# A change to a kernel

A Trainium2 kernel in raw Bass. Each change is traced through the code before it is run; then its result is given, and at the end why.

## The inputs

From the reference program:

~~~python
D_MODEL = 2048
BATCH = 1
SEQ = 256
DEPTH = 1
EPS = 1e-6
ROPE_THETA = 10000.0
Q_BLOCK = 128
MLA_HEADS = 8
MLA_Q_RANK = 768
MLA_KV_RANK = 512
MLA_NOPE = 128
MLA_ROPE = 64
MLA_V = 128
MLA_QK = MLA_NOPE + MLA_ROPE
DIFF_HEADS = 8
DIFF_HD = 64
DIFF_VD = 2 * DIFF_HD
PEER_HEADS = 8
PEER_NKEYS = 128
PEER_EXPERTS = PEER_NKEYS * PEER_NKEYS
PEER_QDIM = 256
PEER_HALF = PEER_QDIM // 2
PEER_TOPK = 16
PEER_CHUNK = 128
OFF_CQ = 0
OFF_CKV = OFF_CQ + MLA_Q_RANK
OFF_KR = OFF_CKV + MLA_KV_RANK
OFF_DQ = OFF_KR + MLA_ROPE
OFF_DK = OFF_DQ + DIFF_HEADS * 2 * DIFF_HD
OFF_DV = OFF_DK + DIFF_HEADS * 2 * DIFF_HD
OFF_GATE = OFF_DV + DIFF_HEADS * DIFF_VD
IN_COLS = OFF_GATE + 2 * D_MODEL
DEPTH_2 = 2
RET_HEADS = 4
RET_HEAD_DIM = D_MODEL // 2 // RET_HEADS
RET_WIDTH = RET_HEADS * RET_HEAD_DIM
CONV_WIDTH = D_MODEL - RET_WIDTH
CONV_K = 3
RET_CHUNK = 128
EVEN_IN = 4 * RET_WIDTH + 4 * CONV_WIDTH
ATTN_HEAD_DIM = 64
ATTN_Q_HEADS = D_MODEL // ATTN_HEAD_DIM
WINDOW = 128
def setup_inputs(seed=0):
    out = dict(first_inputs(seed))
    for name, value in second_inputs(seed + 1).items():
        if name != "x":
            out[name + "_2"] = value
    return out
def setup_inputs(seed=0):
    import zlib
    import numpy as np
    out = dict(_drawn_inputs(seed))
    spreads = {}
    factors = {'b_gate': 4.206,
     'g_cq': 5.305,
     'g_ckv': 3.95,
     'od_norm_w_2': 8.0,
     'od_q_norm_w_2': 8.0,
     'od_k_norm_w_2': 8.0,
     'od_sinks_2': 56.242}
    for name, (base, spread) in spreads.items():
        noise = np.random.default_rng([zlib.crc32(name.encode()), seed]).standard_normal(out[name].shape)
        drawn = base * np.exp(spread * noise) if base else spread * noise
        out[name] = __import__('jax').numpy.asarray(drawn.astype(out[name].dtype))
    for name, factor in factors.items():
        out[name] = (out[name] * factor).astype(out[name].dtype)
    return out
~~~

## The kernel

This version passes the check below. Parts that the changes do not touch are left out, as marked.

~~~python
from contextlib import ExitStack
import concourse.bass as bass
from concourse import mybir
import numpy as np
P = 128
T = 256
D = 2048
F32, F32R, U32 = mybir.dt.float32, mybir.dt.float32r, mybir.dt.uint32
ALU, ACT, AX = mybir.AluOpType, mybir.ActivationFunctionType, mybir.AxisListType
EPS = 1e-6
RAW_SLOTS = 4
DEEP_FROM = {4: 4, 5: 5, 6: 72, 7: 73}
DEEP_TILE = 33
SPLIT_SLOTS = 2
BLOCK = 1024
# ... lines 16 to 27 left out
STREAM = [("w_narrow", 8), ("w_att", 64), ("w_gate", 64), ("w_uq", 9), ("w_ukv", 8), ("w_ob", 16), ("w_oa", 16),
          ("w_out", 32), ("w_qp", 32), ("w_u", 256), ("w_v", 256), ("w_ein", 128), ("w_eout", 32),
          ("w_oin", 72), ("w_oout", 32)]
FIRST = {}
_n = 0
for _name, _count in STREAM:
    FIRST[_name] = _n
# ... lines 35 to 39 left out
N_EXPERT_TILES = 128
# ... lines 41 to 52 left out
N_CELLS = 128 * 128 * DENSE
# ... lines 54 to 63 left out
def row_slots():
    last = {s: -1 for s in range(ROW_SLOTS)}
    slots, uses, before = [], [], []
    count = [0] * (ROW_SLOTS + len(ROW_FROM))
    for m in range(TAIL_PARTS):
        last.update({n: -1 for n, first in ROW_FROM.items() if first == m})
# ... lines 70 to 82 left out
QP_BANKS = [(0, 1, 6, 7), (2, 3, 4, 5)]
LATE = {"merged": {2: 6, 3: 7}, "h2": {1: 6, 2: 7}, "even": {3: 2, 4: 3}, "h4": {1: 6, 2: 7}, "o3": {3: 6, 4: 7}}
def raw_slots():
    last = {s: None for s in range(RAW_SLOTS)}
    order, slots, uses, before = None, [], [], []
    count = [0] * (RAW_SLOTS + len(DEEP_FROM))
    for g in range(N_BLOCKS):
        v = g - FIRST["w_v"]
        if v < 0:
            s = g % RAW_SLOTS
        elif v < 2 * N_EXPERT_TILES:
            last.update({n: None for n, first in DEEP_FROM.items() if first == v})
            s = min(last, key=lambda n: -1 if last[n] is None else last[n])
        else:
            order = order or sorted(range(RAW_SLOTS), key=lambda n: last[n])
            s = order[(g - FIRST["w_ein"]) % RAW_SLOTS]
# ... lines 99 to 107 left out
def qp_tile(k):
    return 2 * HOME_QP[k // 2] + k % 2
FIRST_CHUNK = {}
_n = 0
for _name, _ in STREAM:
    FIRST_CHUNK[_name] = _n
    _n += GEMMS[_name][0] if _name in GEMMS else (N_EXPERT_TILES if _name == "w_u" else 0)
# ... lines 115 to 120 left out
def build(nc, a, out, x2_dram, gates_dram):
    with ExitStack() as ctx:
        def sb(name, cols, dt=F32):
            return ctx.enter_context(nc.sbuf_tensor(name, [P, cols], dt))
        def sem(name):
            return ctx.enter_context(nc.semaphore(name))
# ... lines 127 to 132 left out
        hi = [sb(f"hi{s}", BLOCK, F32R) for s in range(SPLIT_SLOTS)]
        lo = [sb(f"lo{s}", BLOCK, F32R) for s in range(SPLIT_SLOTS)]
# ... lines 135 to 139 left out
        xt_t = sb("xt", 32 * T, F32R)
        xt = xt_t[:, :].rearrange("p (k w t) -> p k w t", k=16, w=2)
        xt_hi, xt_lo = xt[:, :, 0], xt[:, :, 1]
# ... lines 143 to 194 left out
        S_D = [at(82.5 + 1.625 * k, 386) for k in range(3)]
# ... lines 196 to 201 left out
        REP = at(17, 2, P)
        QPT = at(50.5, 16, T)
# ... lines 204 to 227 left out
        ACC = at(96, D)
        ROWS = [at(104 + 4 * k, BLOCK) for k in range(ROW_SLOTS)] + [at(4 * k, BLOCK) for k in range(len(ROW_FROM))]
        TAIL_W = at(120, TAIL_STEPS)
        TAIL_A = at(120.25, TAIL_STEPS)
        TAIL_CELL = at(120.5, TAIL_STEPS).bitcast(U32)
        TAIL_ROW = [at(120.75 + 0.25 * k, TAIL_STEPS).bitcast(U32) for k in range(2)]
        CELL_F, ROW_F = at(122, P), at(122.5, P)
        ROW_F2 = at(123, P)
        STAGE = [at(126 + 0.5 * k, 2, TAIL) for k in range(2)]
        raw = [v[:, :] for v in raw] + [at(122, BLOCK), at(116, BLOCK), at(16, BLOCK), at(20, BLOCK)]
        SHIFTED = at(40, D)
        X3 = at(0, 2, D)
        P2 = at(16, 2, 8192)
        T2 = at(80, 16, T)
        H2 = at(24, 2, D)
        DECAY = at(96, RH, 384)
        COS2, SIN2 = at(102, 2, 128), at(103, 2, 128)
        GATE_IN = [at(104 + 3 * k, GATE_GROUP, DENSE) for k in range(EARLY_SLOTS)]
        gate_slots = xt_t[:, 0:GATE_SLOTS * GATE_GROUP * DENSE].bitcast(F32)\
            .rearrange("p (s g t) -> p s g t", s=GATE_SLOTS, g=GATE_GROUP)
        GATE_IN += [gate_slots[:, k] for k in range(GATE_SLOTS)]
        ST = [at(104 + 1.5 * k, 384) for k in range(2)]
        O2 = at(107, 2, 1024)
        SCR2 = at(115, 2048)
        G_FINAL = at(115, 2048)
        JUNK_E = at(64, 2, D)
        ZT = at(16, 8, T + 2)
        CONVW = at(123, 3, 8)
        P3 = at(16, 2, 4608)
        T3 = at(52, 20, T)
        K3 = at(72, 2, 512)
        QN, KN, SINKS = at(76, 64), at(76.25, 64), at(76.5, 32)
        COS3, SIN3 = at(76.75, 2, 64), at(77.25, 2, 64)
        BAND = at(78, 384)
        SQ3, ROT3 = at(80, 2, 512), at(84, 2, 512)
        KZ3 = at(88, AKV, 2, T)
        S_3 = [at(114 + 1.625 * k, 386) for k in range(3)]
        PT_3 = [at(119 + 1.5 * k, 384) for k in range(2)]
        COSQ, SINQ = at(122, 2, 64), at(122.5, 2, 64)
        COSK, SINK = at(123, 2, 64), at(123.5, 2, 64)
        SS3 = sb("ss3", 72)
        RT3 = sb("rt3", 72)
        RS3 = sb("rs3", 72)
        ss3, rt3, rs3 = [v[:, :].rearrange("p (t n) -> p t n", t=2) for v in (SS3, RT3, RS3)]
        O3 = at(98, 2, D)
        JUNK3 = at(52, 2, W)
        bank = [ctx.enter_context(nc.psum_tensor(f"bank{b}", [P, 512], F32)) for b in range(8)]
        x_in = [sem(f"x_in{q}") for q in range(5)]
        gains_turned = sem("gains_turned")
        gains_ready = sem("gains_ready")
        squared = sem("squared")
        x3_in = sem("x3_in")
        u_sum = sem("u_sum")
        raw_loaded = [sem(f"raw_loaded{s}") for s in range(RAW_SLOTS + len(DEEP_FROM))]
# ... lines 282 to 287 stand in the diff
        turn_out = sem("turn_out")
        side = [sem(f"side{k}") for k in range(12)]
        dve_step = sem("dve_step")
        act_step = sem("act_step")
        norm_in = sem("norm_in")
        norm_root = sem("norm_root")
        tm_ready = sem("tm_ready")
        region_free = sem("region_free")
        act_in = sem("act_in")
        act_out = sem("act_out")
        x2_saved = sem("x2_saved")
        out_saved = sem("out_saved")
        att = [{n: sem(f"att{k}_{n}") for n in ("scores", "masked", "exp", "turned", "taken", "pv", "out")}
               for k in range(3)]
        mixed = sem("mixed")
        score_mm = sem("score_mm")
        qpt_out = sem("qpt_out")
        rstd_turned = sem("rstd_turned")
        rstd_taken = sem("rstd_taken")
        low_out = sem("low_out")
        score_out = sem("score_out")
        zero_ready = sem("zero_ready")
        gates_zeroed = sem("gates_zeroed")
        routed = sem("routed")
        added = sem("added")
        scattered = sem("scattered")
        gates_in = [sem(f"gates_in{g}") for g in range(EARLY_SLOTS + GATE_SLOTS)]
        gated = sem("gated")
        tail_indexed = sem("tail_indexed")
        tail_saved = [sem(f"tail_saved{s}") for s in range(2)]
        acc_zeroed = sem("acc_zeroed")
        acc_in = sem("acc_in")
        rows_in = [sem(f"rows_in{s}") for s in range(ROW_SLOTS + len(ROW_FROM))]
        rows_used = sem("rows_used")
        elems_in = [sem(f"elems_in{s}") for s in range(TAIL_STEPS // TAIL_BATCH)]
        weighed = sem("weighed")
        shifted = sem("shifted")
        tail_part = sem("tail_part")
        whi_ready = sem("whi_ready")
        wlo_ready = sem("wlo_ready")
        ret_mm = sem("ret_mm")
        sq_ready = sem("sq_ready")
        qk_turned = sem("qk_turned")
        qk_taken = sem("qk_taken")
        ret_s = sem("ret_s")
        ret_o = sem("ret_o")
        ret_out = sem("ret_out")
        conv_ready = sem("conv_ready")
        conv_hi = sem("conv_hi")
        conv_lo = sem("conv_lo")
        gain_in = sem("gain_in")
        last_out = sem("last_out")
        def gate_slot(n):
            return n % EARLY_SLOTS if n < EARLY_GROUPS else EARLY_SLOTS + (n - EARLY_GROUPS) % GATE_SLOTS
# ... lines 342 to 345 left out
        def _(sp):
            def load(name, b, i, per):
                g = FIRST[name] + b
                width = a[name].shape[2]
                if i is None:
                    if RAW_LAST[g] is not None:
                        sp.wait_ge(lo_ready, 2 * (RAW_LAST[g] + 1))
                    src = a[name][b]
                else:
                    sp.wait_ge(lo_ready, i * (2 * per) + 2 * (RAW_LAST[g] + 1))
                    src = a[name][i * per + b]
                sp.dma_start(raw[RAW_SLOT[g]][:, 0:width], src).then_inc(raw_loaded[RAW_SLOT[g]], 16)
            def load_oin(b):
                g = FIRST["w_oin"] + b
                nb = GEMMS["w_oin"][1]
                sp.wait_ge(lo_ready, 2 * (RAW_LAST[g] + 1))
                sp.dma_start(raw[RAW_SLOT[g]][:, :], a["w_oin"][OIN_ORDER[b // nb] * nb + b % nb])\
                  .then_inc(raw_loaded[RAW_SLOT[g]], 16)
            def load_v(b, src):
                g = FIRST["w_v"] + b
                sp.wait_ge(lo_ready, 2 * (RAW_LAST[g] + 1))
                sp.dma_start(raw[RAW_SLOT[g]][:, :], a["w_v"][src]).then_inc(raw_loaded[RAW_SLOT[g]], 16)
            def load_eout(b):
                g = FIRST["w_eout"] + b
                nb = GEMMS["w_eout"][1]
                sp.wait_ge(lo_ready, 2 * (RAW_LAST[g] + 1))
                sp.dma_start(raw[RAW_SLOT[g]][:, :], a["w_eout"][b // nb * nb + (b + nb // 2) % nb])\
                  .then_inc(raw_loaded[RAW_SLOT[g]], 16)
            def load_x(q, part=0, parts=1):
                n = W // parts
                s = slice(q * W + part * n, q * W + part * n + n)
                sp.dma_start(X[:, :, s], a["x"].rearrange("(t p) d -> p t d", p=P)[:, :, s])\
                  .then_inc(x_in[4 if part else q], 16)
            def store(c):
                s = slice(c * W, c * W + W)
# ... lines 381 to 389 left out
            for name, n in STREAM:
# ... lines 391 to 398 left out
                if name == "w_v":
                    for b in range(n - 4):
# ... lines 401 to 404 left out
                        if b == DEEP_FROM[6]:
                            sp.wait_ge(block_used, 2 * (FIRST["w_v"] + 2 * DEEP_TILE))
# ... lines 407 to 434 left out
        def _(gp):
# ... lines 436 to 450 left out
            gp.wait_ge(block_used, 2 * 12)
# ... lines 452 to 454 left out
            for c in range(12):
                gp.wait_ge(block_used, 2 * (24 + 6 * c))
# ... lines 457 to 477 left out
            expert_rows = a["w_v"].rearrange("b p c -> (b p) c")
            all_cells = scratch.rearrange("(n one) -> n one", one=1)
            def take_rows(m):
                i, part = divmod(m, 2)
                if m == ROW_FROM[3]:
                    gp.wait_ge(block_used, 2 * (FIRST["w_v"] + 2 * ROW_TILE))
# ... lines 484 to 492 left out
            tiles = scratch[0:N_CELLS].rearrange("(p j t) -> p j t", j=N_EXPERT_TILES, p=P)
            def take_gates(n):
                if n == EARLY_GROUPS:
                    gp.wait_ge(block_used, 2 * FIRST["w_v"])
# ... lines 497 to 500 left out
                gp.dma_start(GATE_IN[gate_slot(n)], tiles[:, GATE_GROUP * n:GATE_GROUP * n + GATE_GROUP])\
# ... lines 502 to 517 left out
            for m in range(ROW_SLOTS, TAIL_PARTS):
# ... lines 519 to 526 left out
                if m >= X2_FROM and m % 4 == 0 and n_x2 < 8:
                    c, t = divmod(n_x2, 2)
                    w = slice(c * W, c * W + W)
                    if n_x2 == 0:
                        gp.wait_ge(block_used, 2 * (FIRST["w_v"] + 2 * 54))
# ... lines 532 to 535 left out
            gp.wait_ge(block_used, 2 * FIRST["w_ein"])
# ... lines 537 to 555 left out
        def diff_unit(u):
            h, rows = u // 2, slice(64 * (u % 2), 64 * (u % 2) + 64)
# ... lines 558 to 567 left out
        ATT = [dict(units=[mla_unit(h) for h in range(H)], scale=MLA_SCALE, mask=CAUSAL, S=S_1, PT=PT_1,
# ... lines 569 to 605 left out
        def _(pe):
            turns = Count()
            ready = Count()
            def turn_pair(pair):
# ... lines 610 to 613 left out
                for k, tile in enumerate(pair):
                    for t in range(2):
                        mm = pe.transpose(dst[:, k * T + t * P:k * T + t * P + P], tile[t], ident[:, :])
                mm.then_inc(turned, 1)
            def gemm_chunk(name, c, i, body, width=W, beside=None, slot=0, first_wait=None, feed=None):
# ... lines 619 to 622 left out
                elif g >= 2:
                    pe.wait_ge(chunk_out, g - 1)
                for q in range(nb):
                    b = FIRST[name] + c * nb + q
# ... lines 627 to 630 left out
                    h_, l_ = hi[b % SPLIT_SLOTS], lo[b % SPLIT_SLOTS]
                    for kk in range(2):
                        there = 2 * b + kk + 1 if i is None else i * (2 * body * nb) + (2 * b + kk + 1)
                        k = 2 * home(name, q) + kk
                        s = slice(kk * width, kk * width + width)
                        first, last = q == 0 and kk == 0, q == nb - 1 and kk == 1
# ... lines 637 to 639 left out
                        pe.wait_ge(hi_ready, there)
                        for t in range(2):
                            pe.matmul(acc[t], xh[t], h_[:, s], start=first, stop=False)
                            pe.matmul(acc[t], xl[t], h_[:, s], start=False, stop=False)
                        pe.wait_ge(lo_ready, there)
                        for t in range(2):
                            mm = pe.matmul(acc[t], xh[t], l_[:, s], start=False, stop=last)
                        if width == W:
                            mm.then_inc(block_used, 1)
                    if width < W:
                        mm.then_inc(block_used, 2)
# ... lines 651 to 682 left out
            def attention_steps(k):
                A, s = ATT[k], att[k]
                U = A["units"]
                def scores(u):
# ... lines 687 to 691 left out
                    for o, q0, k0, n in ((0, 0, 0, 128), (128, 128, 0, 256)):
                        for j, (q, kk) in enumerate(qk):
                            mm = pe.matmul(dst[:, o:o + n], q[:, q0:q0 + 128], kk[:, k0:k0 + n], start=j == 0,
                                           stop=j == len(qk) - 1)
                    mm.then_inc(s["scores"], 1)
                def turn_probs(u):
# ... lines 698 to 702 left out
                    S = A["S"][u % 3]
                    for j, o in enumerate((0, 129, 257)):
                        mm = pe.transpose(dst[:, j * P:j * P + P], S[:, o:o + 128], ident[:, :])
                    mm.then_inc(s["turned"], 1)
# ... lines 707 to 745 left out
            def x_there(j):
                if j == 1:
                    pe.wait_ge(x_in[4], 16)
                elif j % 2 == 0:
# ... lines 750 to 754 left out
            def diff_scores(h):
                if h >= 1:
                    pe.wait_ge(att[1]["masked"], 2 * h)
                for o, q0, k0, n in ((0, 0, 0, 128), (128, 128, 0, 256)):
                    for w in range(2):
                        q, k = ATT[1]["units"][2 * h + w]["qk"][0]
                        mm = pe.matmul(bank[ATT[1]["score_banks"][w]][:, o:o + n], q[:, q0:q0 + 128], k[:, k0:k0 + n],
                                       start=True, stop=True, tile_position=(64 * w, 0))
                mm.then_inc(att[1]["scores"], 2)
            def turn_mixed(h):
# ... lines 765 to 767 left out
                for j, o in enumerate((0, 129, 257)):
                    mm = pe.transpose(bank[5][:, j * P:j * P + P], S_D[2 * h % 3][:, o:o + 128], ident[:, :])
                mm.then_inc(att[1]["turned"], 1)
# ... lines 771 to 802 left out
            turn_pair(pairs("lat")[4])
            def beside_ukv(slot):
                if slot == 5:
                    pe.wait_ge(tm_ready, ready.next())
                if slot >= 5:
                    turn_pair(pairs("ob")[slot - 5])
            gemm("w_uq", first_wait=turned_from(first_lat))
            gemm("w_ukv", tail=4, beside=beside_ukv, first_wait=turned_from(first_lat + 3))
            first_ob = turns.n - 3
            turn_pair(pairs("ob")[3])
            def beside_ob(slot):
                if slot == 4:
                    pe.wait_ge(tm_ready, ready.next())
                if 4 <= slot < 15:
                    turn_pair(pairs("mla")[slot - 4])
            gemm("w_ob", tail=4, beside=beside_ob, first_wait=turned_from(first_ob))
            pe.wait_ge(chunk_out, FIRST_CHUNK["w_oa"] - 1)
            pe.wait_ge(turn_out, turns.n)
            first_oa = turns.n
            feed_oa = attention()
            def merged_there(j):
                pe.wait_ge(chunk_out, FIRST_CHUNK["w_oa"] + j // 2 + 1)
            def beside_oa(slot):
                if slot in (5, 6, 9, 10, 13, 14):
                    j = 2 * (slot // 4 - 1) + (slot % 4 - 1)
                    merged_there(j)
                    turn_pair(pairs("merged")[j])
            gemm("w_oa", tail=4, beside=beside_oa, first_wait=turned_from(first_oa), feed=feed_oa)
            first_merged = turns.n - 6
            def x2_there(j):
                pe.wait_ge(chunk_out, FIRST_CHUNK["w_out"] + j // 2 + 1)
            def beside_out(slot):
                if 24 <= slot < 30:
                    x2_there(slot - 24)
                    turn_pair(pairs("h2")[slot - 24])
            gemm("w_out", tail=4, beside=beside_out, first_wait=turned_from(first_merged),
                 feed=late_feeder("merged", merged_there))
            def qp_scores(c):
                pe.wait_ge(qpt_out, 4 * (c + 1))
                if c == 0:
                    pe.wait_ge(side[4], SIDE_N[4])
                for t in range(2):
                    for j in range(4):
                        mm = pe.matmul(bank[QP_BANKS[c % 2][t]][:, j * P:j * P + P], QPT[:, 4 * c + j, t * P:t * P + P],
                                       KEYS[:, j % 2], start=True, stop=True)
                    mm.then_inc(score_mm, 1)
            def beside_qp(slot):
                if slot in (13, 21, 29, 37):
                    qp_scores(slot // 8 - 1)
                if slot == 13:
                    pe.wait_ge(tm_ready, ready.next())
                    for t in range(2):
                        mm = pe.transpose(bank[7][:, t * P:t * P + P], REP[:, t], ident[:, :])
                    mm.then_inc(rstd_turned, 1)
# ... lines 857 to 863 stand in the diff
                for q in range(8):
                    b = FIRST["w_qp"] + 8 * c + q
                    if c == 0:
                        feed(q)
                        pe.wait_ge(turn_out, first_h2 + q + 1)
                        if q == 0:
                            pe.wait_ge(chunk_out, FIRST_CHUNK["w_qp"] - 1)
                    if c == 1 and q == 0:
                        pe.wait_ge(chunk_out, FIRST_CHUNK["w_qp"])
                        pe.wait_ge(turn_out, turns.n)
                    if c >= 2 and q == 0:
                        pe.wait_ge(qpt_out, 4 * (c - 1))
                        pe.wait_ge(score_out, 2 * (c - 1))
                        pe.wait_ge(rstd_taken, 1)
                    h_, l_ = hi[b % 2], lo[b % 2]
                    for kk in range(2):
                        parts = [slice(kk * W + n * P, kk * W + n * P + P) for n in range(4)]
                        pe.wait_ge(hi_ready, 2 * b + kk + 1)
                        for n in range(4):
                            high_by_tokens(bank[QP_BANKS[c % 2][n]], h_, parts[n], 2 * q + kk, q == 0 and kk == 0)
                        pe.wait_ge(lo_ready, 2 * b + kk + 1)
                        for n in range(4):
                            mm = low_by_tokens(bank[QP_BANKS[c % 2][n]], l_, parts[n], 2 * q + kk, q == 7 and kk == 1)
                        mm.then_inc(block_used, 1)
                    beside_qp(8 * c + q)
            def expert_u(j, i):
                g = FIRST_CHUNK["w_u"] + j
                if i is None and j < 2:
# ... lines 892 to 910 stand in the diff
            for j in range(ROUTE_TILES):
                expert_u(j, None)
            with pe.Fori(0, (N_EXPERT_TILES - ROUTE_TILES) // 4) as i:
                for j in range(4):
                    expert_u(ROUTE_TILES + j, i)
            def expert_v(j, q, b, i, first, last):
                if q == 0:
                    pe.wait_ge(wlo_ready, j + 1 if i is None else i * 2 + (j + 1))
                h_, l_ = hi[b % 2], lo[b % 2]
                w_first = [w_hi[j % 2][:, 0:P], w_lo[j % 2][:, 0:P]]
                w_rest = w_rest_both[j % 2]
                acc = [[bank[4 * t + 2 * q + n][:, :] for t in range(2)] for n in range(2)]
                s = [slice(n * W, n * W + W) for n in range(2)]
                there = 2 * b if i is None else i * 8 + 2 * b
                for n in range(2):
                    pe.wait_ge(hi_ready, there + n + 1)
                    if first and q == 1 and n == 0:
                        pe.wait_ge(added, N_EXPERT_TILES)
                    pe.matmul(acc[n][0], w_first[0], h_[:, s[n]], start=first, stop=False)
                    pe.matmul(acc[n][0], w_first[1], h_[:, s[n]], start=False, stop=False)
                    pe.matmul(acc[n][1], w_rest, h_[:, s[n]], start=first, stop=False)
                pe.wait_ge(lo_ready, there + 2)
                for n in range(2):
                    pe.matmul(acc[n][0], w_first[0], l_[:, s[n]], start=False, stop=last)
                    pe.matmul(acc[n][1], w_rest, l_[:, s[n]], start=False, stop=last).then_inc(block_used, 1)
            pe.wait_ge(score_out, 8)
            for j in range(2):
                for q in range(2):
                    expert_v(j, q, FIRST["w_v"] + 2 * j + q, None, j == 0, False)
            with pe.Fori(1, N_EXPERT_TILES // 2 - 1) as i:
                for j in range(2):
                    for q in range(2):
                        expert_v(j, q, FIRST["w_v"] + 2 * j + q, i, False, False)
            for k in range(4):
                j, q = divmod(V_ORDER[k], 2)
                expert_v(j, q, FIRST["w_v"] + 2 * N_EXPERT_TILES - 4 + k, None, False, j == N_EXPERT_TILES - 1)
            def x3_there(j):
                if j % 2 == 0:
                    pe.wait_ge(x3_in, max(j + 2, 4))
            def ret_scores(h):
                if h >= 2:
                    pe.wait_ge(ret_s, h - 1)
                else:
                    pe.wait_ge(turn_out, turns.n)
                for o, k0, q0, n in ((0, 0, 0, 256), (256, 128, 128, 128)):
                    for j in range(2):
                        mm = pe.matmul(bank[4 + h % 2][:, o:o + n], T2[:, 8 + 2 * h + j, k0:k0 + 128],
                                       T2[:, 2 * h + j, q0:q0 + n], start=j == 0, stop=j == 1)
                mm.then_inc(ret_mm, 1)
            def ret_values(h):
                pe.wait_ge(ret_s, h + 1)
                if h >= 2:
                    pe.wait_ge(ret_out, h - 1)
                s, dst = ST[h % 2], bank[6 + h % 2]
                v = [P2[:, t, 2048 + h * RD:2048 + (h + 1) * RD] for t in range(2)]
# ... lines 966 to 1008 left out
            def turn_qk(pair):
                n = qk_turns.next()
                if n > 1:
                    pe.wait_ge(qk_taken, n - 1)
                for k, tile in enumerate(pair):
                    for t in range(2):
                        mm = pe.transpose(bank[7][:, k * T + t * P:k * T + t * P + P], tile[t], ident[:, :])
                mm.then_inc(qk_turned, 1)
            def beside_oin(slot):
                if slot in (16, 17):
                    if slot == 16:
                        pe.wait_ge(tm_ready, ready.next())
                    turn_qk(pairs("swa")[8 + slot - 16])
                g, part = divmod(slot - 16, 8)
                if 0 <= g < AKV and part in (4, 5):
                    if part == 4:
                        pe.wait_ge(tm_ready, ready.next())
                    turn_qk(pairs("swa")[2 * g + part - 4])
                u = slot - 23
                if 0 <= u < AH:
                    if u % 8 == 0:
                        pe.wait_ge(qk_taken, 2 + 2 * (u // 8 + 1))
                    scores(u)
                if 0 <= u - 3 < AH:
                    turn_probs(u - 3)
                if 0 <= u - 5 < AH:
                    values(u - 5)
                if 65 <= slot < 71:
                    if slot % 2 == 1:
                        pe.wait_ge(tm_ready, ready.next())
                    turn_pair(pairs("o3")[slot - 65])
            gemm("w_oin", tail=9, beside=beside_oin, first_wait=turned_from(first_h4), feed=late_feeder("h4", x4_there))
            first_o3 = turns.n - 6
            def o3_there(j):
                if j == 6:
                    pe.wait_ge(tm_ready, ready.next())
            gemm("w_oout", first_wait=turned_from(first_o3), feed=late_feeder("o3", o3_there))
        @block.scalar
        def _(act):
            steps = Count()
            turns = Count()
            norms = Count()
            norms.next()
            gives = Count()
            def done(ins):
                ins.then_inc(act_step, 1)
                act.wait_ge(act_step, steps.next())
            def split(b, i=None, per=0, width=BLOCK, parts=2):
                if i is None and b >= N_BLOCKS:
                    return
                s, d = RAW_SLOT[b], b % SPLIT_SLOTS
                if i is None:
                    act.wait_ge(raw_loaded[s], 16 * RAW_USE[b])
                else:
# ... lines 1063 to 1069 stand in the diff
                    c = slice(part * width // parts, (part + 1) * width // parts)
                    act.activation(hi[d][:, c], raw[s][:, c], ACT.Copy).then_inc(hi_ready, 2 // parts)
            def gemm(name, head=0, tail=0, beside=None, beside_head=None, feed=None):
                n, nb = GEMMS[name]
                width = 640 if name == "w_narrow" else BLOCK
                loops = (n - head - tail) // 2 if n >= 8 else 0
                b0 = FIRST[name] + 1
                if feed is not None:
                    feed(-1)
                def plain(q):
                    split(b0 + q, width=width if q < n * nb - 1 else BLOCK, parts=1 if width < BLOCK and q < n * nb - 1 else 2)
                    if feed is not None and q < nb:
                        feed(q)
                for q in range(head * nb):
                    plain(q)
                    if beside_head is not None:
                        beside_head(q)
                if loops:
                    with act.Fori(0, loops) as i:
                        for q in range(2 * nb):
                            split(b0 + head * nb + q, i, 2 * nb)
                for q in range((head + 2 * loops) * nb, n * nb):
                    plain(q)
                    if beside is not None and q >= (n - tail) * nb:
                        beside(q - (n - tail) * nb)
            def gain_pair(name, g, j):
                n = turns.next()
                act.wait_ge(turned, n)
                for e in range(2):
                    k = 2 * home(name, j) + e
                    ins = act.activation(xt_hi[:, k], bank[4 + n % 2][:, e * T:e * T + T], ACT.Copy,
                                         scale=gain[:, g + 2 * j + e:g + 2 * j + e + 1])
                ins.then_inc(turn_hi, 1)
            def plain_pair(name, j):
                n = turns.next()
                act.wait_ge(turned, n)
                k = 2 * home(name, j)
                act.activation(xt_hi[:, k:k + 2], bank[4 + n % 2][:, :].rearrange("p (k t) -> p k t", t=T), ACT.Copy)\
                   .then_inc(turn_hi, 1)
            def whole(give, lead=LEAD):
                def feed(q):
                    for j in range(0 if q < 0 else min(8, lead + q), min(8, lead + q + 1)):
                        give(j)
                return feed
            def late(name, give):
                def feed(q):
                    if q in LATE[name]:
                        give(LATE[name][q])
                return feed
            squares = Count()
            def square(src, junk, dst):
                n = squares.next()
                if n > 2:
                    act.wait_ge(squared, n - 2)
# ... lines 1124 to 1133 left out
            def attention_steps(k):
                A, s = ATT[k], att[k]
                U = A["units"]
                def exp(u):
                    act.wait_ge(s["masked"], u + 1)
                    S = A["S"][u % 3]
# ... lines 1140 to 1276 left out
            def take_low(j, i=None):
                b = FIRST["w_u"] + 2 * j + 2
                act.wait_ge(block_used, 2 * b if i is None else i * 16 + 2 * b)
                if j >= 2 or i is not None:
                    act.wait_ge(chunk_out, FIRST_CHUNK["w_u"] + (j - 1 if i is None else i * 4 + (j - 1)))
                act.activation(u_low[j % 2], bank[6 + (FIRST_CHUNK["w_u"] + j) % 2][:, T:2 * T], ACT.Copy)\
# ... lines 1283 to 1298 left out
            def save_tail(k, i=None):
                act.wait_ge(chunk_out, FIRST_CHUNK["w_u"] + (2 * k + 2 if i is None else i * 4 + (2 * k + 2)))
                dst = tail_tiles[:, 2 * k:2 * k + 2] if i is None else tail_tiles[:, bass.ds(i * 4 + 2 * k, 2)]
                act.dma_start(dst, STAGE[k % 2]).then_inc(tail_saved[k % 2], 16)
            def tile_u(j, i=None):
                b = FIRST["w_u"] + 1 + 2 * j
# ... lines 1305 to 1321 left out
            def high_weights(j):
                if j >= 2:
                    act.wait_ge(block_used, 2 * (FIRST["w_v"] + 2 * (j - 1)))
# ... lines 1325 to 1327 left out
            def shift_rest(n):
                s = slice(n * W, n * W + W)
                act.activation(SHIFTED[0:TAIL, s], bank[4 + n][TAIL:P, :], ACT.Copy).then_inc(shifted, 1)
            def split_v(j):
                b = FIRST["w_v"] + 2 * j + 1
# ... lines 1333 to 1337 left out
                if j == N_EXPERT_TILES - 1:
                    act.wait_ge(block_used, 2 * (FIRST["w_ein"] - 2))
# ... lines 1340 to 1354 left out
            def beside_ein(slot):
# ... lines 1356 to 1364 left out
                if 73 <= slot < 77:
                    j = slot - 73
                    act.wait_ge(conv_ready, 2 * j + 2)
                    act.wait_ge(block_used, 2 * (FIRST["w_ein"] + 120 + j + 1))
# ... lines 1369 to 1401 left out
                    square_x4(slot // 8 - 1)
                if 25 <= slot < 31:
                    gain_pair("w_oin", G_H4, slot - 25)
            gemm("w_eout", tail=4, beside=beside_eout, feed=feed_even)
            exp, take = attention_steps(2)
            def beside_oin(slot):
                if 0 <= slot - 27 < AH:
                    take(slot - 27)
                if 0 <= slot - 25 < AH:
                    exp(slot - 25)
                if slot == 1:
                    square_x4(3)
                if slot == 4:
                    group_root(ss[:, 0:2], root[:, 0:2], D)
                if slot == 8:
                    act.wait_ge(chunk_out, FIRST_CHUNK["w_oin"] + 1)
                    for t in range(2):
                        act.activation(SQ3[:, t, 0:256], P3[:, t, 2048:2304], ACT.Square).then_inc(sq_ready, 1)
                if slot == 10:
                    group_root(ss3[:, :, 32:36], rt3[:, :, 32:36], AD)
                g, part = divmod(slot - 16, 8)
                if 0 <= g < AKV and part == 0:
                    act.wait_ge(chunk_out, FIRST_CHUNK["w_oin"] + g + 2)
                    for t in range(2):
                        act.activation(SQ3[:, t], P3[:, t, 512 * g:512 * g + 512], ACT.Square).then_inc(sq_ready, 1)
                if 0 <= g < AKV and part == 2:
                    group_root(ss3[:, :, 8 * g:8 * g + 8], rt3[:, :, 8 * g:8 * g + 8], AD)
                if slot in (61, 62, 66):
                    c = {61: 5, 62: 6, 66: 7}[slot]
                    silu(P3[:, :, 512 * c:512 * c + 512], FIRST_CHUNK["w_oin"] + c)
                if 66 <= slot < 72:
                    plain_pair("w_oout", slot - 66)
            gemm("w_oin", tail=9, beside=beside_oin, feed=late("h4", lambda j: gain_pair("w_oin", G_H4, j)))
            def feed_o3(q):
                if q == 0:
                    silu(P3[:, :, 4096:4608], FIRST_CHUNK["w_oin"] + 8)
                if q in LATE["o3"]:
                    plain_pair("w_oout", LATE["o3"][q])
            gemm("w_oout", feed=feed_o3)
            act.wait_ge(last_out, 2)
            act.dma_start(out[P:2 * P, 3 * W:4 * W], X3[:, 1, 3 * W:4 * W]).then_inc(out_saved, 16)
        @block.vector
        def _(dve):
            steps = Count()
            turns = Count()
            roots = Count()
            gives = Count()
            def done(ins):
                ins.then_inc(dve_step, 1)
                dve.wait_ge(dve_step, steps.next())
            def split(b, i=None, per=0, width=BLOCK, parts=2):
                if i is None and b >= N_BLOCKS:
                    return
                s, d = RAW_SLOT[b], b % SPLIT_SLOTS
# ... lines 1456 to 1461 stand in the diff
            owed = []
            def gemm(name, take, head=0, tail=0, beside=None, beside_head=None, feed=None, spread=False):
                n, nb = GEMMS[name]
                if feed is not None:
                    feed(-1)
                width = 640 if name == "w_narrow" else BLOCK
                loops = (n - head - tail) // 2 if n >= 8 else 0
                def chunk(c, i):
                    b = FIRST[name] + 1 + c * nb
                    g = FIRST_CHUNK[name] + c
                    for q in range(nb):
                        split(b + q, i, 2 * nb, width if q < nb - 1 else BLOCK, 1 if width < BLOCK and q < nb - 1 else 2)
                        while owed:
                            owed.pop(0)()
                        if feed is not None and c == 0:
                            feed(q)
                        if c < head and beside_head is not None:
                            beside_head(c * nb + q)
                        if c >= n - tail and i is None:
                            beside((c - (n - tail)) * nb + q)
                    if i is None:
                        dve.wait_ge(block_used, 2 * (b + nb - 1))
                    else:
                        dve.wait_ge(block_used, i * (4 * nb) + 2 * (b + nb - 1))
                    ins = take(c, i, 0, bank[2 * (g % 2)])
                    if spread:
                        owed.append(lambda: take(c, i, 1, bank[2 * (g % 2) + 1]).then_inc(chunk_out, 1))
                        return
                    ins = take(c, i, 1, bank[2 * (g % 2) + 1])
                    ins.then_inc(chunk_out, 1)
                for c in range(head):
                    chunk(c, None)
                if loops:
                    with dve.Fori(0, loops) as i:
                        for c in range(2):
                            chunk(head + c, i)
                for c in range(head + 2 * loops, n):
                    chunk(c, None)
            def span(c, i, o=0):
                return slice(o + c * W, o + c * W + W) if i is None else bass.ds(i * (2 * W) + (o + c * W), W)
            def copy_to(dst):
                return lambda c, i, t, acc: dve.tensor_copy(dst[:, t, span(c, i)], acc[:, :])
            def plain_pair(name, j):
                n = turns.next()
                dve.wait_ge(turn_hi, n_hi.next())
                k = 2 * home(name, j)
                dve.tensor_tensor(xt_lo[:, k:k + 2], bank[4 + n % 2][:, :].rearrange("p (k t) -> p k t", t=T),
                                  xt_hi[:, k:k + 2].bitcast(F32), ALU.subtract).then_inc(turn_out, 1)
            def gain_pair(name, g, j):
                n = turns.next()
                dve.wait_ge(turn_hi, n_hi.next())
                for e in range(2):
                    k = 2 * home(name, j) + e
                    ins = dve.scalar_tensor_tensor(out=xt_lo[:, k], in0=bank[4 + n % 2][:, e * T:e * T + T],
# ... lines 1516 to 1623 left out
            def gate(n):
                dve.wait_ge(gates_in[gate_slot(n)], 16 * gate_round(n))
                dve.wait_ge(chunk_out, FIRST_CHUNK["w_u"] + GATE_GROUP * (n + 1))
# ... lines 1627 to 1655 left out
            def mix(h):
                dve.wait_ge(att[1]["exp"], 2 * h + 2)
                j = 4 * (h % 4)
                first, second = S_D[2 * h % 3], S_D[(2 * h + 1) % 3]
# ... lines 1660 to 1663 left out
                for qb, cols_ in enumerate((slice(0, 128), slice(129, 385))):
                    ins = dve.scalar_tensor_tensor(out=first[:, cols_], in0=second[:, cols_],
                                                   scalar=rsum[:, j + 2 + qb:j + 3 + qb], in1=first[:, cols_],
# ... lines 1667 to 1676 left out
            def beside_gate(slot):
# ... lines 1678 to 1680 left out
                if slot < 12:
# ... lines 1682 to 1684 left out
                    h = slice(16 * (part % 2), 16 * (part % 2) + 16)
# ... lines 1686 to 1813 left out
            def beside_qp(slot):
# ... lines 1815 to 1826 left out
                if 0 <= c < 4 and n < 4:
                    if n == 0:
                        dve.wait_ge(block_used, 2 * (FIRST["w_qp"] + 8 * (c + 1)))
# ... lines 1830 to 1833 left out
            def top16(lists, v, v2, val, idx):
# ... lines 1835 to 1838 left out
                half = len(lists) // 2
                spots = list(enumerate(lists))
                for part in (spots[:half], spots[half:]):
# ... lines 1842 to 1855 left out
            of_half = lambda v, h, half: v.rearrange("p (t h x) k -> p t h x k", t=2, x=2)[:, :, h, half]
            in_cell = lambda v, h: v.rearrange("p (t h k) -> p t h k", t=2, h=H)[:, :, h]
            wide = lambda v: v.unsqueeze(3).to_broadcast([P, 2, 16, 16])
            def route_head(h):
# ... lines 1860 to 1862 left out
                for half in range(2):
                    dve.tensor_copy(of_half(IDXF, h, half), of_half(IDX, h, half).bitcast(U32))
# ... lines 1865 to 1888 left out
                for half, pick in enumerate((PICK_A, PICK_B)):
                    for t in range(2):
                        ins = dve.tensor_tensor(pick[:, t], pick[:, t], IDXF[:, 16 * t + 2 * h + half].unsqueeze(1)
# ... lines 1892 to 1899 left out
                for t in range(2):
                    c = slice(t * P + 16 * h, t * P + 16 * h + 16)
# ... lines 1902 to 1962 left out
            for slot in range(32):
                split(FIRST["w_qp"] + 1 + slot)
# ... lines 1965 to 1968 left out
            def add_u(j, i=None):
                acc = bank[6 + (FIRST_CHUNK["w_u"] + j) % 2]
# ... lines 1971 to 1976 left out
            for b in range(2 * ROUTE_TILES):
                split(FIRST["w_u"] + 1 + b)
# ... lines 1979 to 1982 left out
            with dve.Fori(0, (EARLY_TILE - ROUTE_TILES) // 4) as i:
                for n in range(8):
                    split(FIRST["w_u"] + 1 + 2 * ROUTE_TILES + n, i, 8)
                    if n % 2 == 0:
                        add_u(ROUTE_TILES - 1 + n // 2, i)
            for j in range(EARLY_TILE, N_EXPERT_TILES):
                split(FIRST["w_u"] + 1 + 2 * j)
                add_u(j - 1)
                split(FIRST["w_u"] + 2 + 2 * j)
# ... lines 1992 to 1996 left out
            def weigh(k):
                dve.wait_ge(elems_in[k], 16 * TAIL_BATCH)
                c = slice(k * TAIL_BATCH, (k + 1) * TAIL_BATCH)
# ... lines 2000 to 2016 left out
            def add_first(n):
                s = slice(n * W, n * W + W)
                dve.tensor_tensor(X3[:, 0, s], bank[n][:, :], H2[:, 0, s], ALU.add).then_inc(x3_in, 1)
            def add_rest(n):
                s = slice(n * W, n * W + W)
# ... lines 2022 to 2024 left out
            def add_shifted(n):
                s = slice(n * W, n * W + W)
# ... lines 2027 to 2030 left out
            for j in range(N_EXPERT_TILES):
                b = FIRST["w_v"] + 2 * j + 1
                if j == N_EXPERT_TILES - 2:
                    low_weights(j + 1)
                if j == N_EXPERT_TILES - 1:
                    dve.wait_ge(block_used, 2 * (FIRST["w_ein"] - 2))
# ... lines 2037 to 2061 left out
            def beside_ein(slot):
# ... lines 2063 to 2105 left out
                if slot in (37, 39):
                    h = slice(0, 4) if slot == 37 else slice(4, 8)
# ... lines 2108 to 2124 left out
                if 46 <= slot < 52:
                    tap, half = divmod(slot - 46, 2)
                    for k in range(4 * half, 4 * half + 4):
# ... lines 2128 to 2161 left out
            def head_ein(slot):
                if slot == 0:
                    dve.wait_ge(block_used, 2 * FIRST["w_ein"])
# ... lines 2165 to 2171 left out
                if 10 <= slot < 14:
                    t, half = divmod(slot - 10, 2)
                    v = X3[:, t, 1024 * half:1024 * half + 1024]
                    done(mul(v, G_FINAL[:, 1024 * half:1024 * half + 1024]))
# ... lines 2176 to 2359 left out
def prepare(v):
# ... lines 2361 to 2366 left out
    a = {
# ... lines 2368 to 2370 left out
        "w_u": np.ascontiguousarray(u.transpose(1, 2, 4, 3, 0)).reshape(-1, P, BLOCK),
        "w_v": np.ascontiguousarray(ev.transpose(1, 2, 0, 3)).reshape(-1, P, BLOCK),
# ... lines 2373 to 2400 left out
~~~

## The check

Each version is built for the chip and then run in the instruction-level simulator with its race detector on. The run must end, and the outputs must be finite and agree with the reference within bounds. A version can fail by a data race, a semaphore race, a deadlock, NaN or inf, wrong values, a read of memory that it has not written, or a refusal by the build. The simulator fills memory that was never written with NaN and refuses most reads of bytes that still belong to an earlier tile. The race detector takes semaphore waits and drains, with what follows from them, as order. Queue order serves between TensorE's matmuls and transposes, except in the row-tile case below; on another engine it does not order a compute instruction's write after an earlier compute instruction's read, whatever the distance. It also counts as data races, when nothing orders them, two engines on one PSUM bank and 32-partition quadrant, reads included; two matmuls from different row tiles of one tiling mode into one bank and quadrant; and two Pool instructions in which different Q7 cores both read or both write the same 16 partitions, the cores being counted from each operand's start partition. A wait on an engine's compute instruction covers its earlier compute instructions. Most reads of SBUF or PSUM bytes last written under another tensor's name are refused, padding included.

## Change 1, to the kernel above

~~~diff
--- before.py
+++ after.py
@@ -282,6 +282,7 @@
         hi_ready = sem("hi_ready")
         lo_ready = sem("lo_ready")
         block_used = sem("block_used")
+        hi_used = sem("hi_used")
         chunk_out = sem("chunk_out")
         turned = sem("turned")
         turn_hi = sem("turn_hi")
@@ -857,7 +858,8 @@
             first_h2 = turns.n - 6
             feed = late_feeder("h2", x2_there)
             def high_by_tokens(acc, h_, s, k, first):
-                pe.matmul(acc[:, :], h_[:, s], xt[:, qp_tile(k)].rearrange("p w t -> p (w t)"), start=first, stop=False)
+                return pe.matmul(acc[:, :], h_[:, s], xt[:, qp_tile(k)].rearrange("p w t -> p (w t)"), start=first,
+                                 stop=False)
             def low_by_tokens(acc, l_, s, k, last):
                 return pe.matmul(acc[:, 0:T], l_[:, s], xt_hi[:, qp_tile(k)], start=False, stop=last)
             for c in range(4):
@@ -892,19 +894,22 @@
                     pe.wait_ge(qpt_out, 4 * 3)
                 else:
                     pe.wait_ge(added, j - 1 if i is None else i * 4 + (j - 1))
+                acc = bank[6 + g % 2]
                 for q in range(2):
                     b = FIRST["w_u"] + 2 * j + q
-                    h_, l_ = hi[b % 2], lo[b % 2]
                     for half in range(2):
                         there = 2 * b + half + 1
-                        tiles = range(4 * half, 4 * half + 4)
                         pe.wait_ge(hi_ready, there if i is None else i * 16 + there)
-                        for kk in tiles:
-                            high_by_tokens(bank[6 + g % 2], h_, slice(kk * P, kk * P + P), 8 * q + kk, 8 * q + kk == 0)
+                        for kk in range(4 * half, 4 * half + 4):
+                            mm = high_by_tokens(acc, hi[b % 2], slice(kk * P, kk * P + P), 8 * q + kk, 8 * q + kk == 0)
+                        mm.then_inc(hi_used, 1)
+                for q in range(2):
+                    b = FIRST["w_u"] + 2 * j + q
+                    for half in range(2):
+                        there = 2 * b + half + 1
                         pe.wait_ge(lo_ready, there if i is None else i * 16 + there)
-                        for kk in tiles:
-                            mm = low_by_tokens(bank[6 + g % 2], l_, slice(kk * P, kk * P + P), 8 * q + kk,
-                                               8 * q + kk == 15)
+                        for kk in range(4 * half, 4 * half + 4):
+                            mm = low_by_tokens(acc, lo[b % 2], slice(kk * P, kk * P + P), 8 * q + kk, 8 * q + kk == 15)
                         mm.then_inc(block_used, 1)
                     if i is None:
                         beside_qp(32 + 2 * j + q)
@@ -1063,7 +1068,10 @@
                     act.wait_ge(raw_loaded[s], i * (16 * per // RAW_SLOTS) + 16 * RAW_USE[b])
                 for part in range(parts):
                     used = 2 * (b - SPLIT_SLOTS) + (2 // parts) * (part + 1)
-                    if i is not None:
+                    if FIRST["w_u"] <= b - SPLIT_SLOTS < FIRST["w_v"]:
+                        used -= 2 * FIRST["w_u"]
+                        act.wait_ge(hi_used, used if i is None else i * (2 * per) + used)
+                    elif i is not None:
                         act.wait_ge(block_used, i * (2 * per) + used)
                     elif b >= SPLIT_SLOTS:
                         act.wait_ge(block_used, used)
@@ -1456,6 +1464,9 @@
                 for part in range(parts):
                     there = 2 * b + (2 // parts) * (part + 1)
                     dve.wait_ge(hi_ready, there if i is None else i * (2 * per) + there)
+                    if FIRST["w_u"] <= b - SPLIT_SLOTS < FIRST["w_v"]:
+                        used = there - 2 * SPLIT_SLOTS
+                        dve.wait_ge(block_used, used if i is None else i * (2 * per) + used)
                     c = slice(part * width // parts, (part + 1) * width // parts)
                     dve.tensor_tensor(lo[d][:, c], raw[s][:, c], hi[d][:, c].bitcast(F32), ALU.subtract)\
                        .then_inc(lo_ready, 2 // parts)
~~~

### Trace

1. The hunks, in order.
- Hunk 1 adds the semaphore `hi_used`.
- Hunk 2 makes `high_by_tokens` return its matmul. The same operands go to the same PSUM bank.
- Hunk 3 reorders `expert_u`: the high matmuls of both blocks of a tile (`hi[0]`, `hi[1]`), with `hi_used` +1 per half, then the low matmuls of both blocks (`lo[0]`, `lo[1]`), with `block_used` +1 per half. The bank is `6 + g % 2`.
- Hunk 4 changes the ScalarE `split`: the write of `hi[d]` for a block whose predecessor `b - 2` lies in `w_u` waits on `hi_used` instead of `block_used`.
- Hunk 5 changes the VectorE `split`: the write of `lo[d]` for the same blocks gets a `block_used` wait.

2. Hunks 1 and 2. `hi_used` has one incrementing engine, TensorE, and starts at zero. All increments come from matmuls, which the Trainium skill's page on TensorE says complete in program order. No other engine meets its waits, so no semaphore race is seen here.

3. PSUM in hunk 3. Does accumulation survive the reorder? The matmul with `8 * q + kk == 0` alone has `start=True`; it is first in both orders and writes all 512 columns. The 15 other high matmuls add to it. The 16 low ones add to columns 0 to 255, the last with `stop` at `8 * q + kk == 15`. Every low matmul follows the clear on the same queue. The sums are the same up to rounding order, and the bank is closed once.

4. Counts, with blocks numbered from `FIRST["w_u"]` as 0. Tile j holds blocks 2j and 2j+1, and after block n's high half-groups `hi_used` is 2(n+1). ScalarE for block b needs `2 * (b - 2) + part + 1`: for block 2, that is 1 and then 2; for block 3, 3 and 4. In a loop with `per` 8 the step is 16, and one PE trip of four tiles gives 4 x 4 = 16. The last user is the second block of `w_v`, which needs 2 x 255 + 2 = 512, and 128 tiles give 512. The values agree. Blocks 0 and 1 have predecessors in `w_qp`, so they keep the `block_used` wait.

5. `block_used` in hunk 5. `there - 2 * SPLIT_SLOTS` is `2 * (b - 2) + part + 1` in absolute numbers, so VectorE overwrites half a `lo` slot only after the low matmuls of block b-2's same half. The total of `block_used` per tile stays 4. The write of `lo` is covered.

6. Does the new order deadlock? Tile j's high matmuls need hi of 2j and 2j+1. ScalarE can write 2j+1 after `hi_used` for 2j-1, which belongs to tile j-1. Tile j's low matmuls need lo of 2j and 2j+1, which VectorE writes after the `block_used` of 2j-2 and 2j-1, also tile j-1. No cycle appears. `beside_qp(32 + 2 * j + q)` acts only at slot 37, which is j=2, q=1, after tile 2's last low group as before. It waits on `qpt_out` 16. No new wait sits ahead of it beyond those just listed.

7. Who else reads `hi[d]`? VectorE does: `dve.tensor_tensor(lo[d][:, c], raw[s][:, c], hi[d][:, c].bitcast(F32), ALU.subtract)`. So a slot of `hi` has two readers per block, the high matmuls and this subtraction. The old wait on `block_used` for b-2 followed a low matmul, which had waited `lo_ready` for b-2, and so it followed VectorE's read as well. The new `hi_used` fires after high matmuls that waited only `hi_ready`. Is VectorE's read still ordered before the overwrite?

8. Block 2 by hand, absolute offset omitted. ScalarE wants to write `hi[0]` first half. Its printed waits are `raw_loaded` for block 2 and `hi_used >= 1`.
- `hi_used` 1 comes from tile 0's first high group on block 0. TensorE had waited `hi_ready` 1 there. The `lo_ready` wait for block 0 now stands later, behind all 16 high matmuls.
- `raw_loaded` for block 2 follows the load, which waits `lo_ready` at `2 * (RAW_LAST[g] + 1)`. With `s = g % RAW_SLOTS` and four slots, the slot's last block is -2, so this covers VectorE only through block -2, not block 0.
Nothing in `split` ties the write to VectorE's subtraction on block 0.

9. A middle trip: j=60, blocks 120 and 121. ScalarE writing block 122 into `hi[0]` waits `hi_used` 241, then 242. The raw load gives VectorE through block 118. TensorE's earlier low groups of tile 59 give VectorE through block 119. VectorE's read of block 120 has no edge to it, and VectorE may be held in the routing work or by its new `block_used` wait. The gap is therefore reachable in time as well as formally open.

10. Can ScalarE's other waits cover it? `take_low(j)` waits `block_used` at 2(2j+2), which does imply VectorE through block 2j+1. The body of `tile_u`, where it is called, is left out. VectorE pairs `split(2j+1)`, `add_u(j-1)`, `split(2j+2)`. If ScalarE likewise places `take_low(j-1)` in tile j, that covers through block 2j-1, and the write of 2j+2 over block 2j stays open. Its `chunk_out` wait reaches only tile j-3. A `take_low(j)` placed before `split(2j+2)` would cover it, and the printed lines do not show that.

11. `save_tail(k)` waits `chunk_out` for tile 2k+1, whose `add_u` follows VectorE's split of block 4k+5. At best it would cover one parity of tiles, depending on its unseen place. The blocks of the other parity stay uncovered.

12. The last trip: block 256, the first of `w_v`, goes over block 254 with `hi_used` 509 and 510. VectorE's read of 254 is open in `split` in the same way. `hi_ready` waits on VectorE do not help, since they order the read after its own data, not before the next overwrite.

13. Weighing. Accumulation, counts, the `lo` slots and progress all close. The fault is the write-after-read on `hi[d]`: ScalarE's copy of block b against VectorE's subtraction for block b-2, since the wait that carried `lo_ready` was replaced by one that does not. It can be met as early as block 2 of `w_u`. If a late subtraction happened it would also give wrong low parts, but the race detector would report the unordered pair first. What remains uncertain is the unseen place of `take_low` in `tile_u`. The forecast is a data race on `hi`.

Verdict before the run: it fails with a data race (chance of passing: 10 in 100).

### Result

The version failed with a data race.

~~~text
RaceCondition: Single-core race (core 0)
WRITE(hi1) without proper synchronization with prior op READ(hi1) which is DVE instruction #948, but this WRITE is only synchronized with DVE instructions through #943.
Prior Instruction I-24600 : DVE TensorTensor wait:S[hi_ready]>=499 out=[dt.float32r@lo1_set:[[1024, 128], [1, 512]]] in=[dt.float32@raw1_set:[[1024, 128], [1, 512]], dt.float32@hi1_set:[[1024, 128], [1, 512]]] op=AluOpType.subtract  update:S[lo_ready]++1
Current Instruction I-17595 : ACT Activation wait:S[hi_used]>=1 out=[dt.float32r@hi1_set:[[1024, 128], [1, 512]]] in=[dt.float32@raw3_set:[[1024, 128], [1, 512]], 0, 1, 0] func=ActivationFunctionType.Copy  update:S[hi_ready]++1
~~~

## Trying a fix

Step 8 found it, except for the slot: `FIRST["w_u"]` is 249, so the subtraction is block 249's first half (`hi_ready` 499 on `hi1`), overwritten by block 251 from `raw3` at `hi_used` 1. ScalarE needs `lo_ready` 499 besides `hi_used`.

~~~diff
--- before.py
+++ after.py
@@ -1070,4 +1070,5 @@
                     used = 2 * (b - SPLIT_SLOTS) + (2 // parts) * (part + 1)
                     if FIRST["w_u"] <= b - SPLIT_SLOTS < FIRST["w_v"]:
+                        act.wait_ge(lo_ready, used if i is None else i * (2 * per) + used)
                         used -= 2 * FIRST["w_u"]
                         act.wait_ge(hi_used, used if i is None else i * (2 * per) + used)
~~~

Before the subtraction, `used` is the absolute count of block `b - 2`'s same half, which is what `lo_ready` reaches after VectorE's read of `hi`. In a loop both grow by 16 a trip. That read needs `lo` freed by block `b - 4`'s low matmuls, all in an earlier tile, so no cycle appears. `hi` is still freed without its own low matmuls. The remaining risk is a second fault resting on left-out lines; a pass is likely. Chance of passing: 88 in 100.

The patched version passed the check.

The run confirms that the added `lo_ready` wait clears the reported race and causes no deadlock; the patched version was not run on a chip. It cures the fault and gives up only a copy into `hi` running ahead of the subtraction that still reads it. The forecast's "all in an earlier tile" is false for blocks 251 and 252: there `b - 4` is 247 or 248, in `w_qp`.

## Why change 1 failed

ScalarE's write must be ordered after every earlier reader of the slot by its waits and what follows from them; the rule comes from the check. Before the change, the `block_used` wait followed a low matmul that had itself waited on `lo_ready`, so one wait covered both readers. A chip is exposed too: the Trainium skill's overview calls unsynchronised concurrent access between engines a real hazard, and a late subtraction would use the wrong high part.

The trace in hindsight. Step 7 decided it, by finding the second reader of `hi[d]`; step 8 placed it at the right pair of blocks.

Two steps have a wrong slot, since 249 is odd. Step 8: "ScalarE wants to write `hi[0]` first half"; block 251 goes to `hi[1]`. Step 9: "ScalarE writing block 122 into `hi[0]`"; 249 + 122 = 371 also goes to `hi[1]`. The `hi_used` values given there, 1 and 241, are right.

Steps 10 and 11 rested on the left-out body of `tile_u`; the message settles that no unseen wait covers block 251, and leaves later tiles open. Step 9's routing delay was a guess. Its claim that the new `block_used` wait may hold VectorE there is false: the subtraction of block 120 waits for low matmuls of block 118, which TensorE finishes in tile 59, before the high group that raises `hi_used` to 241. The patched version's pass supports step 6's finding of no deadlock.

To carry over. When a buffer's release wait is moved to an earlier event, list every engine that reads the buffer and check that the writer's waits together still imply each read, including reads the old wait covered only through another instruction's own wait.
